# A change to a kernel

A Trainium2 kernel in raw Bass. Each change is traced through the code before it is run; then its result is given, and at the end why.

## The inputs

From the reference program:

~~~python
D_MODEL = 1024
BATCH = 1
SEQ = 256
DEPTH = 1
PLE_DIM = 256
MIX_WIDTH = D_MODEL
HG_WIDTH = D_MODEL // 2
HG_HEADS = 4
HG_DK = HG_WIDTH // HG_HEADS
HG_DV = HG_WIDTH // HG_HEADS
HG_CHUNK = 64
SB_WIDTH = MIX_WIDTH - HG_WIDTH
SB_HEADS = 8
SB_DH = SB_WIDTH // SB_HEADS
SB_BLOCK = 128
D_FF = -(-8 * D_MODEL // (3 * 256)) * 256
IN_COLS = 4 * HG_WIDTH + 3 * SB_WIDTH
EPS = 1e-6
D_MIX = D_MODEL
D_LRU = D_MIX // 2
LRU_HEADS = 8
LRU_HEAD_DIM = D_LRU // LRU_HEADS
CONV_WIDTH = 4
LRU_C = 8.0
D_GLA = D_MIX - D_LRU
GLA_HEADS = 4
GLA_DV = D_GLA // GLA_HEADS
GLA_DK = GLA_DV // 2
GLA_GATE_RANK = 16
GLA_GATE_NORM = 16.0
GLA_CHUNK = 64
N_GROUPS = 4
EXPERTS_PER_GROUP = 8
N_EXPERTS = N_GROUPS * EXPERTS_PER_GROUP
TOP_K = 2
D_EXPERT = D_MODEL // 2
MOE_BLOCK = 256
D_IN_PROJ = 2 * D_LRU + 2 * GLA_HEADS * GLA_DK + 2 * D_GLA + GLA_GATE_RANK
_drawn_inputs = setup_inputs
def setup_inputs(seed=0):
    out = dict(first_inputs(seed))
    for name, value in second_inputs(seed + 1).items():
        if name != "x":
            out[name + "_2"] = value
    return out
def setup_inputs(seed=0):
    import zlib
    import numpy as np
    out = dict(_drawn_inputs(seed))
    spreads = {}
    factors = {'conv_b_2': 3.393,
     'lru_br_2': 23.312,
     'lru_bi_2': 7.56,
     'gla_ba_2': 8.0,
     'b_coarse_2': 28.581,
     'b_fine_2': 8.0}
    for name, (base, spread) in spreads.items():
        noise = np.random.default_rng([zlib.crc32(name.encode()), seed]).standard_normal(out[name].shape)
        drawn = base * np.exp(spread * noise) if base else spread * noise
        out[name] = __import__('jax').numpy.asarray(drawn.astype(out[name].dtype))
    for name, factor in factors.items():
        out[name] = (out[name] * factor).astype(out[name].dtype)
    return out
~~~

## The kernel

This version passes the check below. Parts that the changes do not touch are left out, as marked.

~~~python
from contextlib import ExitStack
import concourse.bass as bass
from concourse import mybir
F32 = mybir.dt.float32
F32R = mybir.dt.float32r
I32 = mybir.dt.int32
U32 = mybir.dt.uint32
ALU = mybir.AluOpType
ACT = mybir.ActivationFunctionType
AX = mybir.AxisListType
P = 128
EPS = 1e-6
# ... lines 13 to 15 left out
def build_program(nc, d, out):
    T, D = d["x"].shape[1:]
    KT = D // P
    TT = T // P
# ... lines 20 to 36 left out
    NG = d["w_coarse_2"].shape[2]
    EPG = NE // NG
    TOPK = 2
    SLOTS = TOPK * T
    WIN = 32
# ... lines 42 to 45 left out
    assert (T, D, DE, NE) == (256, 1024, 512, 32) and HW == 512
    ctx = ExitStack()
    with ctx:
        def sb(name, shape, dt=F32):
            return ctx.enter_context(nc.sbuf_tensor(name, shape, dt))
        shared, sqs, outs = {}, 0, 0
        for n, (norm, sq_pairs, out_tiles) in enumerate((
# ... lines 53 to 61 left out
        for layers in ((("proj1", IN1 // 512), ("proj2", IN2 // 512)),
                       (("wout1", D // 512), ("pgate", D // 512), ("wout2", D // 512))):
# ... lines 64 to 85 left out
        for engine, steps in (
                ("act_a", (("gain_ready", 1), ("x_hi", 8), ("hT_ready", 4), ("vec_ready", 2), ("pT_ready", 1), ("lb_ready", 2),
                           ("csig_ready", 1), ("hg_sig", 4), ("vtok_ready", 4),
                           ("half_kept", 2 * (levels - 1)), ("a_ready", 8),
                           ("pp_out", 4))),
# ... lines 91 to 97 stand in the diff
                           ("sx_ready", 8), ("hg_mul", 2), ("mix_out", 4),
                           ("h1_ready", 4), ("r_sq", 1), ("yss", 1), ("h2_ready", 4),
                           ("h3_ready", 4))),
                ("dve_b", (("gs_ready", 1), ("lam_v", 3), ("conv0", 8), ("gs2_ready", 1), ("conv1", 8), ("ls_ready", 1),
                           ("b64_ready", 8), ("b256_ready", 2), ("la_ready", 4), ("gi_ready", 1),
# ... lines 103 to 105 left out
                           ("cs_ready", 1), ("a_set", 1), ("dm_ready", 1), ("counts_in", 1),
# ... lines 107 to 121 left out
        def sem(name):
            name, _ = shared.get(name, (name, 0))
            if name not in sems:
                sems[name] = ctx.enter_context(nc.semaphore(name))
            return sems[name]
        def with_float32r(name, shape):
            at = -(-nc.sbuf_base // 32) * 32
            plain = sb(name, shape)
            return plain, nc.alloc_sbuf_tensor_at(name + "_r", shape, F32R, offset=at)
# ... lines 131 to 156 left out
        ident = sb("ident", [P, P])
# ... lines 158 to 179 left out
        VO, at = {}, 0
        for name, n in VROWS:
            VO[name] = at
            at += n
        NV = at
        def v(name, k=0):
            return vec[:, VO[name] + k:VO[name] + k + 1]
        bank = [ctx.enter_context(nc.psum_tensor(f"bank{i}", [P, 512], F32)) for i in range(4)]
        acc = ctx.enter_context(nc.psum_tensor("acc", [P, 4, 512], F32))
        bank += [acc[:, i, :] for i in range(4)]
# ... lines 190 to 204 left out
        def upto(name, value=1):
            _, before = shared.get(name, (name, 0))
            return sem(name), value + before
# ... lines 208 to 212 left out
        wout1 = ("wout1", d["w_out"][0], D // 256, (2, 3), (4, 5, 9, 10), None, SRC_LO)
        pgate = ("pgate", d["ple_gate"][0], D // 256, (2, 3), (6, 7, 8, 9), (2, 3), SRC_LO)
        proj2 = ("proj2", d["w_in_2"][0], IN2 // 256, (0, 1), (10, 4, 6, 7), (0, 1), SRC_HI)
        wout2 = ("wout2", d["w_out_2"][0], D // 256, (2, 3), (5, 8, 9, 11), (2, 3), SRC_LO)
# ... lines 217 to 224 left out
        def proj2_load(sp, c):
# ... lines 226 to 228 left out
            at = PROJ2_ORDER[c] * 256
            sp.dma_start(slot[proj2[3][j]].rearrange("p (k n) -> p k n", k=KT),
                         proj2[1].rearrange("(k p) n -> p k n", p=P)[:, :, at:at + 256]
# ... lines 232 to 244 left out
        def act_hi(act, layer, i, j):
            name, sl, parts = layer[0], layer[3], layer[4]
            act.wait_ge(*upto(f"{name}_full{j}", i * 16 + 16))
            for h in range(2):
                c = slice(h * HALF, (h + 1) * HALF)
                act.activation(slot_r[parts[2 * j]][:, c], slot[sl[j]][:, c], ACT.Copy
                               ).then_inc(sem(f"{name}_hi{j}"), 1)
        def dve_lo(dve, layer, i, j):
            name, sl, parts = layer[0], layer[3], layer[4]
            for h in range(2):
                c = slice(h * HALF, (h + 1) * HALF)
                dve.wait_ge(*upto(f"{name}_hi{j}", i * 2 + (h + 1)))
                dve.tensor_tensor(slot_r[parts[2 * j + 1]][:, c], slot[sl[j]][:, c],
                                  slot_r[parts[2 * j]][:, c].bitcast(F32), ALU.subtract
# ... lines 259 to 265 left out
        def act_dense(act, layer, dst, func=ACT.Copy):
# ... lines 267 to 282 left out
        def act_source(act, name, src, at, ready):
            for b in range(4):
                ready(b)
                act.activation(tile(R24_r[:, at[0]:at[0] + KT * T], 2 * b, 2), tile(src, 2 * b, 2),
                               ACT.Copy).then_inc(sem(f"{name}_src_hi"), 1)
        def dve_source(dve, name, src, at):
            for b in range(4):
                dve.wait_ge(*upto(f"{name}_src_hi", b + 1))
                dve.tensor_tensor(tile(R24_r[:, at[1]:at[1] + KT * T], 2 * b, 2),
                                  tile(src, 2 * b, 2),
                                  tile(R24_r[:, at[0]:at[0] + KT * T], 2 * b, 2).bitcast(F32),
                                  ALU.subtract).then_inc(sem(f"{name}_src_lo"), 1)
        def pe_chunk(pe, b, parts, at, name, ready=None):
            w_hi, w_lo = slot_r[parts[0]], slot_r[parts[1]]
            x_hi, x_lo = (R24_r[:, a:a + KT * T] for a in at)
            for t in range(2):
                for k in range(KT):
                    if ready and t == 0:
                        ready(k)
                    c = slice(k * 256 + t * P, k * 256 + (t + 1) * P)
# ... lines 303 to 307 left out
        def pe_dense(pe, layer, ready):
            name, n, parts, bk, at = layer[0], layer[2], layer[4], layer[5], layer[6]
# ... lines 310 to 318 left out
        def rms_of(name):
            at = {"nsb": T, "npost": 2 * T, "nfpost": 2 * T}.get(name, 0)
# ... lines 321 to 323 left out
        def act_root(act, name, src, width):
            act.wait_ge(*upto(f"{name}_ss"))
            act.activation(rms_of(name), src, ACT.Sqrt, bias=epsc[:, :],
                           scale=1.0 / width).then_inc(sem(f"{name}_rms"), 1)
# ... lines 328 to 342 left out
        def dve_rinv(dve, name):
            dve.wait_ge(*upto(f"{name}_rms"))
            dve.reciprocal(rms_of(name), rms_of(name)).then_inc(sem(f"{name}_rinv"), 1)
# ... lines 346 to 356 left out
        og_rms, og_scale = rms[:, 0:T], acc[:, :, 0:T]
# ... lines 358 to 383 left out
        rt = V4
        rs = vrow[:, 96:P]
# ... lines 386 to 388 left out
        iot = p_tok
# ... lines 390 to 396 left out
        h2_hi, h2_lo = R24_r[:, 0:KT * T], R24_r[:, KT * T:2 * KT * T]
# ... lines 398 to 411 left out
        slot_diag = [S4[:, 512 + n * P:512 + (n + 1) * P] for n in range(4)]
# ... lines 413 to 458 left out
        def _(sp):
# ... lines 460 to 567 left out
            sp.dma_start(bcf[:, 0:NG], d["b_coarse_2"]).then_inc(sem("rw_in"), 16)
            sp.dma_start(bcf[:, NG:NL], d["b_fine_2"]).then_inc(sem("rw_in"), 16)
            sp_rest(sp, wout2)
            def expert_part(name, e, par):
                at, w = {"wg": (0, "w_gate_2"), "wu": (1, "w_up_2"), "wd": (2, "w_down_2")}[name]
# ... lines 573 to 596 left out
            sp.wait_ge(*upto("xtok_done", 4))
# ... lines 598 to 624 left out
        def _(pool):
            pool.memset(ones[:, :], 1.0).then_inc(sem("ones_set"), 1)
            pool.memset(ident[:, :], 0.0).then_inc(sem("c0"), 1)
# ... lines 628 to 749 left out
            def expert(i, par):
                windows = pool.value_load(tbl[0:1, bass.ds(i * NBUF + (NW_AT + par), 1)],
                                          min_val=0, max_val=NWIN)
                with pool.If(windows > 0):
# ... lines 754 to 757 left out
                    def gather(w, first=False):
                        at = nc.s_assert_within(
# ... lines 760 to 764 left out
                        for n, (k0, k1) in enumerate(((0, 5), (5, KT))):
                            pool.tensor_copy(xw[:, k0 * WIN:k1 * WIN].rearrange("p (k s) -> p k s", s=WIN),
                                             xs_view[n][:, :, bass.ds(at, WIN)]).then_inc(sem("xw"), 1)
# ... lines 768 to 777 left out
        def _(act):
# ... lines 779 to 789 left out
            act.activation(vec[:, 0:KT], bank[4][:, 0:KT], ACT.Copy).then_inc(sem("gain_ready"), 1)
            act.wait_ge(*upto("gain_ready"))
            for k in range(KT):
                act.wait_ge(*upto("xT_done", k // 2 + 1))
                act.activation(tile(R24_r, k), bank[XT_BANKS[k // 2]][:, (k % 2) * T:(k % 2 + 1) * T],
                               ACT.Copy, scale=v("attn_pre_norm", k)).then_inc(sem("x_hi"), 1)
# ... lines 796 to 806 left out
            act.activation(vec[:, KT:NV], bank[4][:, P + KT:P + NV], ACT.Copy).then_inc(sem("vec_ready"), 1)
# ... lines 808 to 810 left out
            act.activation(rms_of("n1"), bank[7][:, 0:T], ACT.Sqrt, bias=epsc[:, :],
                           scale=1.0 / D).then_inc(sem("n1_rms"), 1)
# ... lines 813 to 818 left out
            act.activation(pT[:, :], bank[5][:, :], ACT.Copy).then_inc(sem("pT_ready"), 1)
# ... lines 820 to 842 left out
            def soft(n):
                step, part = n // 2, slice(n % 2 * 1536, n % 2 * 1536 + 1536)
# ... lines 845 to 865 left out
            for li in range(len(ALL_LEVELS) - 1):
# ... lines 867 to 877 left out
                act.activation(blocks(level_k(li + 1), L)[:, :, L:2 * L],
                               blocks(level_k(li), L)[:, :, L:2 * L], ACT.Copy
# ... lines 880 to 883 left out
            act.activation(mod_row(0), bank[ADA_BANK[0]][:, :], ACT.Copy).then_inc(sem("ada_row"), 1)
            act_first(act, wout1)
            for h in range(SB_HEADS):
                act.wait_ge(*upto("sx_ready", h + 1))
                act.activation(zb[:, h * 384:(h + 1) * 384], zb[:, h * 384:(h + 1) * 384], ACT.Exp
# ... lines 889 to 892 left out
            for b in range(2):
                act.wait_ge(*upto("hg_mul", b + 1))
                act.activation(tile(R24_r, 2 * b, 2), tile(mixin, 2 * b, 2), ACT.Copy
                               ).then_inc(sem("wout1_src_hi"), 1)
            for b in range(2):
                act.wait_ge(*upto("osb_done", b + 1))
                for m in range(2):
                    k = 2 * b + m
                    act.activation(tile(R24_r, HT + k), bank[2 + b][:, m * T:(m + 1) * T], ACT.Copy,
                                   scale=v("sb_out_norm", k)).then_inc(sem("wout1_src_hi"), 1)
# ... lines 903 to 908 left out
            act.activation(slot_r[6], slot[0], ACT.Copy).then_inc(sem("gate_hi"), 1)
            act.wait_ge(*upto("up_full", 16))
            act.activation(slot_r[8], slot[1], ACT.Copy).then_inc(sem("up_hi"), 1)
# ... lines 912 to 921 left out
            act_root(act, "npost", bank[6][:, 0:T], D)
            for b in range(4):
                act.wait_ge(*upto("h1_ready", b + 1))
                for k in range(2 * b, 2 * b + 2):
                    act.activation(tile(R24_r[:, SRC_HI[0]:SRC_HI[0] + KT * T], k), tile(hT, k), ACT.Copy,
                                   scale=v("ffn_pre_norm", k)).then_inc(sem("ffn_src_hi"), 1)
                act_square(act, "nffn", b, tile(hT, 2 * b, 2), uT)
            act_root(act, "nffn", bank[7][:, 0:T], D)
            def ffn_parts(i, last):
                act.wait_ge(*upto("gate_done", i + 1))
                if not last:
                    act.wait_ge(*upto("gate_full", i * 16 + 32))
                    act.activation(slot_r[6], slot[0], ACT.Copy).then_inc(sem("gate_hi"), 1)
# ... lines 935 to 938 left out
                act.activation(slot_r[10], slot[4], ACT.Copy).then_inc(sem("down_hi"), 1)
                act.wait_ge(*upto("hid_ready", i + 1))
                act.activation(T4_r[:, 0:512], S4[:, 512:1024], ACT.Copy).then_inc(sem("hid_hi"), 1)
                if not last:
                    act.wait_ge(*upto("up_full", i * 16 + 32))
                    act.wait_ge(*upto("up_done", i + 1))
                    act.activation(slot_r[8], slot[1], ACT.Copy).then_inc(sem("up_hi"), 1)
# ... lines 946 to 955 left out
            act.activation(rms_of("nfpost"), rms_of("nfpost"), ACT.Sqrt, bias=epsc[:, :],
                           scale=1.0 / D).then_inc(sem("nfpost_rms"), 1)
            for b in range(4):
                act.wait_ge(*upto("pp_done", b + 1))
                act.activation(tile(xk, 2 * b, 2), bank[PP_BANKS[b]][:, :], ACT.Copy
# ... lines 961 to 985 left out
            act_root(act, "nmix2", bank[7][:, 0:T], D)
# ... lines 987 to 990 left out
            for b in range(1, ADA_B):
                act.wait_ge(*upto("ada_summed", b))
                act.activation(mod_row(b), bank[ADA_BANK[b]][:, :], ACT.Copy).then_inc(sem("ada_row"), 1)
            def proj2_out(c):
                i, j = divmod(c, 2)
                at, func = PROJ2_ORDER[c], ACT.Silu if PROJ2_ORDER[c] >= 8 else ACT.Copy
                act.activation(tile(projR, 2 * at, 2), bank[j][:, :], func
# ... lines 998 to 1008 left out
            act.activation(glr[:, :], bank[4][0:GATE_RANK, 0:T], ACT.Copy).then_inc(sem("glr_out"), 1)
# ... lines 1010 to 1017 left out
            act.activation(lsx[:, 512:1024], lsx[:, 512:1024], ACT.Exp, scale=-1.0
# ... lines 1019 to 1024 left out
            act.activation(e2[0], b64, ACT.Exp, scale=IG).then_inc(sem("ge_ready"), 1)
            act.activation(e2[1], b64, ACT.Exp, scale=-IG).then_inc(sem("ge_ready"), 1)
            for n in range(2):
                act.wait_ge(*upto("gd_ready", 2 * n + 2))
                act.activation(er[n], er[n], ACT.Exp, scale=IG).then_inc(sem("ge_ready"), 1)
            proj2_step(4)
            for n, (b0, dst, bias) in enumerate(((2, T4, "lru_br_2"), (4, G4, "lru_bi_2"))):
# ... lines 1032 to 1037 left out
            act.activation(A8, T4[:, :], ACT.Exp).then_inc(sem("lru_a"), 1)
            act.wait_ge(*upto("conv1", 8))
            act.activation(th, T4[:, :], ACT.Tanh, scale=-1.0).then_inc(sem("lru_th"), 1)
            proj2_step(6)
            for t in range(TT):
                act.wait_ge(*upto("gv_done", t + 1))
                act.activation(GV[:, t * HW:(t + 1) * HW], bank[4 + t][:, :], ACT.Copy
# ... lines 1045 to 1050 left out
            for b in range(2):
                act.wait_ge(*upto("gelu_in", b + 1))
                act.activation(tile(gel, 2 * b, 2), tile(gel, 2 * b, 2), ACT.Tanh,
                               scale=SQRT_2_OVER_PI).then_inc(sem("gelu_tanh"), 1)
            for b in range(2):
# ... lines 1056 to 1058 left out
                act.activation(tile(XC, 2 * b, 2), bank[2 + b][:, :], ACT.Copy).then_inc(sem("og_out"), 1)
# ... lines 1060 to 1066 left out
            act.activation(og_rms, bank[6][:, T:2 * T], ACT.Sqrt, bias=epsc[:, :], scale=1.0 / P
                           ).then_inc(sem("og_rms"), 1)
# ... lines 1069 to 1071 left out
            def wout2_hi(b):
                act.wait_ge(*upto("mix2_ready", max(1, b)))
                act.activation(tile(R24_r, 2 * b, 2), tile(mixin, 2 * b, 2), ACT.Copy
# ... lines 1075 to 1081 left out
            for j in range(2):
                act.wait_ge(*upto(f"wout2_done{j}", 1))
                act_hi(act, wout2, 1, j)
            for b in range(4):
                act.wait_ge(*upto("x2_ready", 2 * b + 2))
                act_square(act, "nffn2", b, tile(hT, 2 * b, 2), xk)
# ... lines 1088 to 1110 stand in the diff
                act.wait_ge(*upto("xs_done", k + 1))
                act.activation(xs_tile(k), bank[k % 2][:, :], ACT.Identity, scale=gain_x[:, k:k + 1],
                               bias=shift_x[:, k:k + 1]).then_inc(sem("xs_out"), 1)
            act.wait_ge(*upto("tbl_ready"))
            def expert(i, par):
                windows = act.value_load(tbl[0:1, bass.ds(i * NBUF + (NW_AT + par), 1)],
                                         min_val=0, max_val=NWIN)
                with act.If(windows > 0):
                    before = act.value_load(tbl[0:1, bass.ds(i * NBUF + (WB_AT + par), 1)],
                                            min_val=0, max_val=MAXWIN)
                    def window(now):
# ... lines 1122 to 1125 left out
                        act.activation(
                            hidT.rearrange("p (c s) -> p c s", c=2),
                            bank[2][:, 0:T].rearrange("p (c s) -> p c s", c=2)
                            [:, :, 2 * WIN:P], ACT.Copy).then_inc(sem("ht_out"), 1)
                        act.wait_ge(*upto("y_scaled", now))
                        act.activation(yp_hi, yb, ACT.Copy).then_inc(sem("yp_hi"), 1)
# ... lines 1132 to 1142 left out
            for t in range(TT):
                act.activation(scrap[:, t * D:(t + 1) * D].rearrange("p (g n) -> p g n", g=4),
                               acc[:, :, t * 256:(t + 1) * 256], ACT.Square,
                               accum_out=rs[:, 20 + t:21 + t]).then_inc(sem("fin_ss"), 1)
            act.wait_ge(*upto("fin_ss", TT))
            act.activation(rs[:, 22:22 + TT], rs[:, 20:20 + TT], ACT.Sqrt, bias=epsc[:, :],
                           scale=1.0 / D).then_inc(sem("fin_rms"), 1)
        @block.tensor
        def _(pe):
# ... lines 1152 to 1154 left out
            pe.transpose(bank[4][:, 0:KT], vrow[0:KT, :], ident[0:KT, 0:KT]).then_inc(sem("gT_done"), 1)
            pe.wait_ge(*upto("x_in", 16))
            for b in range(4):
                for k in range(2):
                    for t in range(TT):
                        mm = pe.transpose(bank[XT_BANKS[b]][:, k * T + t * P:k * T + (t + 1) * P],
                                          x_tok[:, t * D + (2 * b + k) * P:t * D + (2 * b + k + 1) * P],
                                          ident[:, :])
# ... lines 1163 to 1179 left out
            pe.transpose(bank[4][:, P:P + NV], vrow[0:NV, :], ident[0:NV, 0:NV])
            pe.transpose(bank[4][:, 2 * P:2 * P + 6 * KT], brow[0:6 * KT, :], ident[0:6 * KT, 0:6 * KT]
# ... lines 1182 to 1191 left out
            for k in range(PLE // P):
                for t in range(TT):
                    mm = pe.transpose(bank[5][:, k * T + t * P:k * T + (t + 1) * P],
                                      p_tok[:, t * PLE + k * P:t * PLE + (k + 1) * P], ident[:, :])
# ... lines 1196 to 1205 left out
            for n, first in enumerate((8, 24)):
                for t in range(TT):
                    if n:
                        pe.wait_ge(*upto("vtok_ready", t + 1))
                    for c in range(4):
                        mm = pe.transpose(bank[2 + t][:, c * P:(c + 1) * P],
                                          half(projR, first + c, t), ident[:, :])
                    mm.then_inc(sem("vtok_done"), 1)
            pe.wait_ge(*upto("vtok_ready", 2 * TT))
            for h in range(SB_HEADS):
                if h >= 4:
                    pe.wait_ge(*upto("z_out", h - 3))
                r = slice((h % 2) * 64, (h % 2) * 64 + 64)
# ... lines 1219 to 1232 left out
            for li, L in enumerate(ALL_LEVELS):
# ... lines 1234 to 1250 left out
            def mod(b):
                pe.wait_ge(*upto("ada_row", b + 1))
                for c in range(4):
                    mm = pe.transpose(bank[ADA_BANK[b]][:, c * P:(c + 1) * P],
                                      mod_row(b)[:, c * P:(c + 1) * P], ident[:, :])
# ... lines 1256 to 1291 left out
            def wout1_chunk(i, j, first=False):
# ... lines 1293 to 1296 left out
                for t in range(2):
                    for k in range(KT):
                        if first and t == 0:
                            pe.wait_ge(*upto("wout1_src_lo", k // 2 + 1 if k < HT else k - 1))
                        c = slice(k * 256 + t * P, k * 256 + (t + 1) * P)
# ... lines 1302 to 1322 left out
            def down(i, first, last):
                pe.wait_ge(*upto("down_lo", i + 1))
                pe.wait_ge(*upto("hid_lo", i + 1))
                for k in range(2):
                    x_hi, x_lo = T4_r[:, k * T:(k + 1) * T], T4_r[:, 512 + k * T:512 + (k + 1) * T]
                    for m in range(KT):
                        o = bank[2 + m // 2][:, (m % 2) * T:(m % 2 + 1) * T]
                        c = slice(k * D + m * P, k * D + (m + 1) * P)
# ... lines 1331 to 1356 left out
            for b in range(4):
                if PP_BANKS[b] == 2:
                    pe.wait_ge(*upto("nfpost_out", 2))
                for m in range(2):
                    for k in range(PLE // P):
                        mm = pe.matmul(bank[PP_BANKS[b]][:, m * T:(m + 1) * T],
                                       slot[5][:, k * D + (2 * b + m) * P:k * D + (2 * b + m + 1) * P],
# ... lines 1364 to 1406 left out
            def gla_scores(n, L):
# ... lines 1408 to 1410 left out
                for h in range(GLA_HEADS):
                    r = slice((h % 2) * 64, (h % 2) * 64 + 64)
                    for t in range(TT):
# ... lines 1414 to 1416 left out
                        at = (h // 2) * T
                        mm = pe.matmul(bank[6 + h % 2][:, at + t * P:at + (t + 1) * P],
                                       k2[n % 2][r, at + kt * P:at + (kt + 1) * P],
                                       q2[n % 2][r, at + qt * P:at + (qt + 1) * P],
# ... lines 1421 to 1431 left out
            for t in range(TT):
                for c in range(4):
                    mm = pe.transpose(bank[4 + t][:, c * P:(c + 1) * P], half(projR, 12 + c, t),
                                      ident[:, :])
# ... lines 1436 to 1439 left out
            for h in range(GLA_HEADS):
                o = bank[2 + h // 2][:, (h % 2) * T:(h % 2 + 1) * T]
                v0, v1 = (GV[:, t * HW + h * P:t * HW + (h + 1) * P] for t in range(TT))
                at = (h % 2) * 512 + (h // 2) * T
                pe.matmul(o[:, 0:P], v0, S4[:, at:at + P], start=True, stop=True)
                xat = (h % 2) * T + (h // 2) * P
                pe.matmul(o[:, P:T], v0, SX2[:, xat:xat + P], start=True, stop=False)
                mm = pe.matmul(o[:, P:T], v1, S4[:, at + P:at + T], start=False, stop=True)
# ... lines 1448 to 1459 left out
            for h in range(GLA_HEADS):
                mm = pe.matmul(og_scale[:, h, :], pick[h * 32:(h + 1) * 32, :],
                               og_rms[h * 32:(h + 1) * 32, :], start=True, stop=True)
            mm.then_inc(sem("og_rows"), 1)
            def wout2_half(j, ks):
                w_hi, w_lo = (slot_r[n] for n in wout2[4][2 * j:2 * j + 2])
                for t in range(2):
                    for k in ks:
                        if t == 0:
                            pe.wait_ge(*upto("wout2_src_lo", k // 2 + 1))
                        c = slice(k * 256 + t * P, k * 256 + (t + 1) * P)
# ... lines 1471 to 1495 left out
            def token_sums(b):
                for k in range(2 * b, 2 * b + 2):
                    for t in range(TT):
                        mm = pe.matmul(acc[:, b, t * T + (k % 2) * P:t * T + (k % 2 + 1) * P],
                                       half(hT, k, t), ident[:, :],
                                       start=(k % 2 == 0 and t == 0), stop=True,
                                       skip_group_check=True)
                mm.then_inc(sem("xtok_done"), 1)
# ... lines 1504 to 1527 left out
            A0, A1 = rt[:, TA:TA + NE], rt[:, TA + NE:TA + 2 * NE]
            pe.matmul(bank[1][0:NE, 3 * NE:3 * NE + 1], A0, ones[:, 0:1], start=True, stop=False)
            pe.matmul(bank[1][0:NE, 3 * NE:3 * NE + 1], A1, ones[:, 0:1], start=False, stop=True)
            pe.matmul(bank[1][:, 0:NE], tri_lt[:, :], A0, start=True, stop=True)
            pe.matmul(bank[1][:, NE:2 * NE], ones[:, 0:P], A0, start=True, stop=False)
            pe.matmul(bank[1][:, NE:2 * NE], tri_lt[:, :], A1, start=False, stop=True)
            pe.matmul(bank[1][:, 2 * NE:3 * NE], ones[:, 0:P], A0, start=True, stop=False)
# ... lines 1535 to 1540 stand in the diff
                return pe.matmul(bank[k % 2][:, :], h2_lo[:, c], Psel_r[:, t, :], start=False,
                                 stop=(t == TT - 1))
            pe.wait_ge(*upto("psel_ready", 1))
            pe.wait_ge(*upto("h2lo", 1))
            gather(0, 0)
            gather(1, 0)
            pe.wait_ge(*upto("psel_ready", TT))
            pe.wait_ge(*upto("h2lo", TT))
            for k in range(KT):
                if k == 3:
                    pe.wait_ge(*upto("counts_set", 3))
                    pe.matmul(bank[2][0:NE, 0:3], tri_lt[0:NE, 0:NE], counts3, start=True, stop=True
                              ).then_inc(sem("before_done"), 1)
                if k == 6:
                    pe.wait_ge(*upto("perm_set", 2))
                    pe.matmul(bank[3][:, 0:NV5 * NO + 1], ones[0:NE, 0:P], permv, start=True, stop=True
                              ).then_inc(sem("table_done"), 1)
                if k >= 2:
# ... lines 1559 to 1565 stand in the diff
                mm = pe.matmul(bank[2 + n // 4][:, (n % 4) * P:(n % 4 + 1) * P], ones[:, 0:P],
                               slot_diag[n], start=True, stop=True)
            mm.then_inc(sem("slot_rows"), 1)
            def combine(last=False):
                for t in range(TT):
                    for part in (yp_hi, yp_lo):
                        for g in range(P // WIN):
                            band = slice(g * WIN, (g + 1) * WIN)
# ... lines 1574 to 1578 left out
            def expert(i, par):
# ... lines 1580 to 1582 left out
                with pe.If(windows > 0):
                    before = pe.value_load(tbl[0:1, bass.ds(i * NBUF + (WB_AT + par), 1)],
                                           min_val=0, max_val=MAXWIN)
                    def window(w, now):
# ... lines 1587 to 1602 left out
                        for c in range(2):
                            mm = pe.transpose(bank[2][:, c * P:(c + 1) * P], hidw[:, c:2 * P:2],
                                              ident[:, :])
# ... lines 1606 to 1609 left out
                        for f in range(DE // P):
                            at = (f % 2) * 2 * WIN + (f // 2) * WIN
                            for g in range(4):
                                mm = pe.matmul(
                                    bank[3][g * WIN:(g + 1) * WIN, 0:T], hidT[:, at:at + WIN],
                                    down[:, f * D + g * 256:f * D + (g + 1) * 256],
# ... lines 1616 to 1630 left out
        def _(dve):
            signal_free(dve, "dve")
            dve.wait_ge(*upto("gain_ready"))
            for k in range(KT):
                dve.wait_ge(*upto("x_hi", k // 2 * 2 + 2))
                dve.scalar_tensor_tensor(
# ... lines 1637 to 1639 left out
                    op0=ALU.mult, op1=ALU.subtract).then_inc(sem("x_lo"), 1)
# ... lines 1641 to 1643 left out
            dve.tensor_tensor(small[:, 0:4], vec[:, g:g + HT], vec[:, g + HT:g + 2 * HT],
                              ALU.subtract).then_inc(sem("lbd_ready"), 1)
            dve.wait_ge(*upto("n1_rms"))
            dve.reciprocal(rms_of("n1"), rms_of("n1")).then_inc(sem("n1_rinv"), 1)
# ... lines 1648 to 1736 left out
            for li in range(len(LEVELS)):
                grow(li)
                collect(li + 1, 2 * (li % 2), li)
                if li == 6:
                    dve.wait_ge(*upto("sp", 6))
                    for n in range(2):
                        c = slice(n * 1536, (n + 1) * 1536)
# ... lines 1744 to 1759 left out
            for h in range(SB_HEADS):
                c = slice(h * 384, (h + 1) * 384)
# ... lines 1762 to 1780 left out
            for b in range(2):
                dve.wait_ge(*upto("wout1_src_hi", 4 + 2 * b))
                for m in range(2):
                    k = 2 * b + m
                    dve.scalar_tensor_tensor(
                        out=tile(R24_r[:, KT * T:2 * KT * T], HT + k), in0=bank[2 + b][:, m * T:(m + 1) * T],
                        scalar=v("sb_out_norm", k), in1=tile(R24_r, HT + k).bitcast(F32),
                        op0=ALU.mult, op1=ALU.subtract).then_inc(sem("wout1_src_lo"), 1)
# ... lines 1789 to 1834 left out
            def ffn_source(b):
                for k in range(2 * b, 2 * b + 2):
                    dve.wait_ge(*upto("ffn_src_hi", k + 1))
                    dve.scalar_tensor_tensor(out=tile(src_lo, k), in0=tile(hT, k),
                                             scalar=v("ffn_pre_norm", k), in1=tile(src_hi, k).bitcast(F32),
                                             op0=ALU.mult, op1=ALU.subtract).then_inc(sem("ffn_src_lo"), 1)
# ... lines 1841 to 1846 left out
            def ada_mac(m, a, z):
# ... lines 1848 to 1852 left out
                else:
                    dve.wait_ge(*upto("ada_mac", m - 1))
                    ins = dve.scalar_tensor_tensor(out=total, in0=raw, scalar=c, in1=total,
# ... lines 1856 to 1947 left out
            def proj2_source(b):
                for k in range(2 * b, 2 * b + 2):
                    dve.wait_ge(*upto("proj2_src_hi", k + 1))
                    dve.scalar_tensor_tensor(out=tile(src_lo, k), in0=tile(uT, k), scalar=modT[:, k:k + 1],
                                             in1=tile(src_hi, k).bitcast(F32), op0=ALU.add,
                                             op1=ALU.subtract).then_inc(sem("proj2_src_lo"), 1)
# ... lines 1954 to 1977 left out
            dve.scalar_tensor_tensor(out=ls, in0=ls, scalar=0.0, in1=lsx[:, 512:1024], op0=ALU.min,
                                     op1=ALU.subtract).then_inc(sem("ls_ready"), 1)
# ... lines 1980 to 1990 left out
            for n, L in enumerate((64, P)):
                bv, ev = blocks(b256, L), blocks(er[n], L)
                ref = bv[:, :, L - 1:L].to_broadcast([P, 512 // (2 * L), L])
                dve.tensor_tensor(ev[:, :, 0:L], ref, bv[:, :, 0:L], ALU.subtract
                                  ).then_inc(sem("gd_ready"), 1)
                dve.tensor_tensor(ev[:, :, L:2 * L], bv[:, :, L:2 * L], ref, ALU.subtract
# ... lines 1997 to 2070 left out
            dve.wait_ge(*upto("og_rms"))
            dve.reciprocal(og_rms, og_rms).then_inc(sem("og_rinv"), 1)
            dve_lo(dve, wout2, 0, 1)
            def wout2_lo(b):
                dst = tile(T4_r, 2 * b, 2) if b < 2 else tile(R24_r, KT + 2 * b, 2)
                dve.wait_ge(*upto("wout2_src_hi", b + 1))
                dve.tensor_tensor(dst, tile(mixin, 2 * b, 2), tile(R24_r, 2 * b, 2).bitcast(F32),
                                  ALU.subtract).then_inc(sem("wout2_src_lo"), 1)
# ... lines 2079 to 2136 left out
            def step(ins):
                ins.then_inc(sem("route"), 1)
                steps[0] += 1
                dve.wait_ge(*upto("route", steps[0]))
            def tab(at, n=NE):
                return rt[:, at:at + TT * n].rearrange("p (t n) -> p t n", t=TT)
            def val(i):
                return rs[:, i * TT:(i + 1) * TT]
            def over(i, n):
                return val(i).unsqueeze(2).to_broadcast([P, TT, n])
# ... lines 2147 to 2152 left out
            dve.reciprocal(val(9), val(9)).then_inc(sem("nffn2_rinv"), 1)
            dve.wait_ge(*upto("nffn2_rinv"))
            dve.wait_ge(*upto("crow_out"))
            for t in range(TT):
                dve.scalar_tensor_tensor(out=lgv[:, t, :], in0=bank[t][:, 0:NL], scalar=rs[:, 18 + t:19 + t],
                                         in1=crow, op0=ALU.mult, op1=ALU.add).then_inc(sem("lg_out"), 1)
            dve.wait_ge(*upto("lg_out", TT))
            step(dve.tensor_reduce(val(0), lgv[:, :, 0:NG], AX.X, ALU.max))
            dve.tensor_tensor(tab(0, NG), lgv[:, :, 0:NG], over(0, NG), ALU.subtract
                              ).then_inc(sem("cs_ready"), 1)
            step(dve.tensor_tensor(tab(64, NG), lgv[:, :, 0:NG], over(0, NG), ALU.is_equal))
            def first_of(eq, iota, dst, n, i, same=ALU.is_equal):
                step(dve.scalar_tensor_tensor(out=eq, in0=eq, scalar=-1000.0, in1=iota,
                                              op0=ALU.mult, op1=ALU.add))
                step(dve.tensor_reduce(val(i), eq, AX.X, ALU.min))
                step(dve.tensor_tensor(dst, eq, over(i, n), same))
            first_of(tab(64, NG), ic, tab(128, NG), NG, 1, ALU.not_equal)
            others = tab(128, NG).unsqueeze(3).to_broadcast([P, TT, NG, EPG])
            step(dve.scalar_tensor_tensor(
                out=tab(192).rearrange("p t (g e) -> p t g e", e=EPG), in0=others, scalar=NEG_BIG,
                in1=lgv[:, :, NG:NL].rearrange("p t (g e) -> p t g e", e=EPG),
                op0=ALU.mult, op1=ALU.add))
            step(dve.tensor_reduce(val(5), tab(192), AX.X, ALU.max))
            step(dve.tensor_tensor(tab(256), tab(192), over(5, NE), ALU.is_equal))
            first_of(tab(256), ie, tab(TA1), NE, 1)
            step(dve.scalar_tensor_tensor(out=tab(192), in0=tab(TA1), scalar=2 * NEG_BIG,
                                          in1=tab(192), op0=ALU.mult, op1=ALU.add))
            step(dve.tensor_reduce(val(6), tab(192), AX.X, ALU.max))
            step(dve.tensor_tensor(tab(256), tab(192), over(6, NE), ALU.is_equal))
            first_of(tab(256), ie, tab(TA2), NE, 1)
            dve.tensor_tensor(tab(TA), tab(TA1), tab(TA2), ALU.add).then_inc(sem("a_set"), 1)
            dve.tensor_tensor(val(4), val(6), val(5), ALU.subtract).then_inc(sem("dm_ready"), 1)
            dve.wait_ge(*upto("ec_ready"))
            step(dve.tensor_reduce(val(2), tab(0, NG), AX.X, ALU.add))
            step(dve.reciprocal(val(2), val(2)))
            for t in range(TT):
                c = slice(t * D, (t + 1) * D)
                dve.wait_ge(*upto("h2tok", t + 1))
                dve.scalar_tensor_tensor(out=h2_lo[:, c].rearrange("p (g n) -> p g n", g=4),
# ... lines 2192 to 2202 stand in the diff
            dve.wait_ge(*upto("base_zero"))
            dve.tensor_copy(evals[:, 2:3], bank[1][0:NE, 3 * NE:3 * NE + 1]).then_inc(sem("counts_in"), 1)
            step(dve.tensor_tensor(
                tab(320), bank[1][:, 0:2 * NE].rearrange("p (t n) -> p t n", t=TT),
                base[:, 0:NE].unsqueeze(1).to_broadcast([P, TT, NE]), ALU.add))
            for c, ta in enumerate((TA1, TA2)):
                step(dve.tensor_tensor(tab(ta), tab(ta), tab(320), ALU.mult))
                step(dve.tensor_reduce(val(12 + c), tab(ta), AX.X, ALU.add))
            dve.drain().then_inc(sem("slots_set"), 1)
            for t in range(TT):
                s1, s2 = (rs[:, (12 + c) * TT + t:(12 + c) * TT + t + 1] for c in range(2))
                step(dve.tensor_scalar(Psel_r[:, t, :], iot[:, :], s1, None, ALU.is_equal))
                dve.scalar_tensor_tensor(out=Psel_r[:, t, :], in0=iot[:, :], scalar=s2,
# ... lines 2216 to 2223 left out
            step(dve.tensor_tensor(permv[:, 0:NWIN], count.to_broadcast([NE, NWIN]),
                                   iot[0:NE, 0:T:WIN], ALU.is_gt))
            step(dve.tensor_reduce(evals[:, 3:4], permv[:, 0:NWIN], AX.X, ALU.add))
            dve.tensor_tensor(counts3[:, 2:3], evals[:, 3:4], kept, ALU.max
                              ).then_inc(sem("counts_set"), 1)
# ... lines 2229 to 2234 stand in the diff
            step(dve.scalar_tensor_tensor(out=ordkey, in0=counts3[:, 1:2], scalar=-1000.0,
                                          in1=bank[2][0:NE, 1:2], op0=ALU.mult, op1=ALU.add))
            step(dve.tensor_scalar(perm, iot[0:NE, 0:NO], 1000.0, ordkey, ALU.subtract, ALU.is_equal))
            dve.wait_ge(*upto("evals_set", 3))
            dve.tensor_copy(permv[:, NV5 * NO:NV5 * NO + 1], counts3[:, 2:3]).then_inc(sem("perm_set"), 1)
# ... lines 2240 to 2245 left out
            def by_rank(at):
                return bank[3][:, at:at + NO].unsqueeze(2).to_broadcast([P, NO, NWIN])
# ... lines 2248 to 2250 left out
            step(dve.tensor_tensor(past.rearrange("p (e w) -> p e w", w=NWIN), inside, by_rank(COUNT),
                                   ALU.is_ge))
            step(dve.tensor_tensor(row.rearrange("p (e w) -> p e w", w=NWIN), inside, by_rank(START),
# ... lines 2254 to 2265 left out
            def expert(i, par):
                windows = dve.value_load(tbl[0:1, bass.ds(i * NBUF + (NW_AT + par), 1)],
                                         min_val=0, max_val=NWIN)
                with dve.If(windows > 0):
                    before = dve.value_load(tbl[0:1, bass.ds(i * NBUF + (WB_AT + par), 1)],
                                            min_val=0, max_val=MAXWIN)
                    def window(w, now):
# ... lines 2273 to 2296 left out
                        dve.tensor_tensor(yp_lo, yb, yp_hi.bitcast(F32), ALU.subtract
# ... lines 2298 to 2309 left out
            dve.reciprocal(rs[:, 22:22 + TT], rs[:, 22:22 + TT]).then_inc(sem("fin_rinv"), 1)
            dve.wait_ge(*upto("fin_rinv"))
            for t in range(TT):
                dve.scalar_tensor_tensor(
                    out=y_out[:, t * D:(t + 1) * D].rearrange("p (g n) -> p g n", g=4),
                    in0=acc[:, :, t * 256:(t + 1) * 256], scalar=rs[:, 22 + t:23 + t],
# ... lines 2316 to 2339 left out
~~~

## The check

Each version is built for the chip and then run in the instruction-level simulator with its race detector on. The run must end, and the outputs must be finite and agree with the reference within bounds. A version can fail by a data race, a semaphore race, a deadlock, NaN or inf, wrong values, a read of memory that it has not written, or a refusal by the build. The simulator fills memory that was never written with NaN and refuses most reads of bytes that still belong to an earlier tile. The race detector takes semaphore waits and drains, with what follows from them, as order. Queue order serves between TensorE's matmuls and transposes, except in the row-tile case below; on another engine it does not order a compute instruction's write after an earlier compute instruction's read, whatever the distance. It also counts as data races, when nothing orders them, two engines on one PSUM bank and 32-partition quadrant, reads included; two matmuls from different row tiles of one tiling mode into one bank and quadrant; and two Pool instructions in which different Q7 cores both read or both write the same 16 partitions, the cores being counted from each operand's start partition. A wait on an engine's compute instruction covers its earlier compute instructions. Most reads of SBUF or PSUM bytes last written under another tensor's name are refused, padding included.

## Change 1, to the kernel above

~~~diff
--- before.py
+++ after.py
@@ -91,7 +91,7 @@
                 ("act_b", (("lam", 3), ("glr_out", 1), ("ga", 5), ("ge_ready", 4),
                            ("lgate_out", 8), ("lru_a", 1), ("lru_th", 1), ("gv_out", 2),
                            ("lru_root", 1), ("gelu_tanh", 2), ("og_out", 2), ("og_sq", 2),
-                           ("og_rms", 1), ("h2tok", 2), ("ec_ready", 1),
+                           ("og_rms", 1), ("ec_ready", 1), ("h2tok", 2),
                            ("e21_ready", 1), ("xs_out", 8))),
                 ("dve_a", (("x_lo", 8), ("lbd_ready", 1), ("csil_ready", 1), ("crep_ready", 8), ("f_ready", 4),
                            ("q_ready", 1), ("k_ready", 4), ("hgate_ready", 4), ("z_out", 8),
@@ -1088,23 +1088,22 @@
             act.wait_ge(*upto("nffn2_ss"))
             act.activation(rs[:, 18:18 + TT], bank[0][:, 64:64 + TT], ACT.Sqrt, bias=epsc[:, :],
                            scale=1.0 / D).then_inc(sem("nffn2_rms"), 1)
-            act.wait_ge(*upto("nffn2_rinv"))
+            act.wait_ge(*upto("cs_ready"))
+            act.activation(rt[:, 0:TT * NG], rt[:, 0:TT * NG], ACT.Exp).then_inc(sem("ec_ready"), 1)
             act.wait_ge(*upto("xtok_done", 4))
             for t in range(TT):
                 act.activation(h2_hi[:, t * D:(t + 1) * D].rearrange("p (g n) -> p g n", g=4),
                                acc[:, :, t * T:(t + 1) * T], ACT.Copy, scale=rs[:, 18 + t:19 + t]
                                ).then_inc(sem("h2tok"), 1)
-            act.wait_ge(*upto("cs_ready"))
-            act.activation(rt[:, 0:TT * NG], rt[:, 0:TT * NG], ACT.Exp).then_inc(sem("ec_ready"), 1)
             act.wait_ge(*upto("dm_ready"))
             act.activation(rs[:, 8:8 + TT], rs[:, 8:8 + TT], ACT.Exp).then_inc(sem("e21_ready"), 1)
             act.wait_ge(*upto("gt2_rows"))
             act.activation(gt2band, bank[2][:, 0:256], ACT.Copy).then_inc(sem("gt2_band"), 1)
             act.wait_ge(*upto("slots_set"))
-            for n, at in enumerate((12, 13, 7, 8)):
+            for n in range(2):
                 for t in range(TT):
                     act.activation(slot_diag[n * TT + t], ident[:, :],
-                                   ACT.Copy, scale=rs[:, at * TT + t:at * TT + t + 1]
+                                   ACT.Copy, scale=rs[:, (12 + n) * TT + t:(12 + n) * TT + t + 1]
                                    ).then_inc(sem("slot_diag"), 1)
             act.wait_ge(*upto("mx_ready", 3))
             for k in range(KT):
@@ -1535,6 +1534,8 @@
             pe.matmul(bank[1][:, 2 * NE:3 * NE], ones[:, 0:P], A1, start=False, stop=True
                       ).then_inc(sem("rank_done"), 1)
             pe.wait_ge(*upto("gt2_band"))
+            for n in range(6):
+                pe.matmul(bank[3][:, :], ident[:, :], iot[:, :], start=True, stop=True)
             def gather(k, t):
                 c = slice(t * D + k, (t + 1) * D, KT)
                 pe.matmul(bank[k % 2][:, :], h2_hi[:, c], Psel_r[:, t, :], start=(t == 0), stop=False)
@@ -1559,7 +1560,8 @@
                     pe.wait_ge(*upto("xs_out", k - 1))
                     gather(k, 0)
                 gather(k, 1).then_inc(sem("xs_done"), 1)
-            pe.wait_ge(*upto("slot_diag", 4 * TT))
+            pe.wait_ge(*upto("slot_diag", 2 * TT))
+            pe.wait_ge(*upto("weight_diag", 2 * TT))
             pe.wait_ge(*upto("tbl_ready"))
             pe.wait_ge(*upto("slot_ix"))
             for n in range(4 * TT):
@@ -2192,11 +2194,6 @@
                                          in0=acc[:, :, t * T:(t + 1) * T], scalar=rs[:, 18 + t:19 + t],
                                          in1=h2_hi[:, c].bitcast(F32).rearrange("p (g n) -> p g n", g=4),
                                          op0=ALU.mult, op1=ALU.subtract).then_inc(sem("h2lo"), 1)
-            dve.wait_ge(*upto("e21_ready"))
-            step(dve.tensor_scalar(val(7), val(4), 1.0, None, ALU.add))
-            step(dve.reciprocal(val(7), val(7)))
-            step(dve.tensor_tensor(val(7), val(7), val(2), ALU.mult))
-            step(dve.tensor_tensor(val(8), val(7), val(4), ALU.mult))
             dve.wait_ge(*upto("rank_done"))
             step(dve.tensor_tensor_scan(base[:, 1:NE + 1], ones[:, 0:NE], bank[1][:, 2 * NE:3 * NE], 0.0,
                                         ALU.mult, ALU.add))
@@ -2229,6 +2226,16 @@
             dve.wait_ge(*upto("counts_set", 3))
             dve.tensor_copy(evals[:, 3:4], counts3[:, 2:3]).then_inc(sem("evals_set"), 1)
             dve.memset(hidw[0:2 * WIN, :], 0.0)
+            dve.wait_ge(*upto("e21_ready"))
+            step(dve.tensor_scalar(val(7), val(4), 1.0, None, ALU.add))
+            step(dve.reciprocal(val(7), val(7)))
+            step(dve.tensor_tensor(val(7), val(7), val(2), ALU.mult))
+            step(dve.tensor_tensor(val(8), val(7), val(4), ALU.mult))
+            for n in range(2):
+                for t in range(TT):
+                    dve.tensor_scalar(slot_diag[(2 + n) * TT + t], ident[:, :],
+                                      rs[:, (7 + n) * TT + t:(7 + n) * TT + t + 1], None, ALU.mult
+                                      ).then_inc(sem("weight_diag"), 1)
             dve.wait_ge(*upto("before_done"))
             dve.tensor_copy(evals[:, 1:2], bank[2][0:NE, 0:1]).then_inc(sem("evals_set"), 1)
             dve.tensor_copy(evals[:, 4:5], bank[2][0:NE, 2:3]).then_inc(sem("evals_set"), 1)
~~~

### Trace

1. The hunks, in order.
- H1: in the `act_b` list, `ec_ready` (1) now stands before `h2tok` (2). This alters their offsets on the shared semaphore.
- H2: ScalarE loses `wait nffn2_rinv`. The `cs_ready` wait and the Exp on `rt[:, 0:TT*NG]` move ahead of the `h2_hi` copies. The `slot_diag` loop shrinks from columns (12, 13, 7, 8) to (12, 13), writing `slot_diag[0..3]` only.
- H3: six matmuls `ident.T @ iot` into all of `bank[3]`, placed after `wait gt2_band`.
- H4: TensorE waits `slot_diag` 4 and `weight_diag` 4 instead of `slot_diag` 8.
- H5: VectorE loses `wait e21_ready` and four steps on `val(7)`, `val(8)` before `wait rank_done`.
- H6: that block returns after the `hidw` memset, followed by four `tensor_scalar` writes of `slot_diag[4..7]` on the new semaphore `weight_diag`.

2. H1: do the offsets match the new order? `upto` adds `before` to the value. Call the total up to `og_rms` B. ScalarE now increments B+1 (`ec_ready`), B+2 and B+3 (`h2tok`), B+4 (`e21_ready`), then eight `xs_out`. The list gives the same sequence. VectorE waits `ec_ready` = B+1, then `h2tok` 1 and 2 = B+2, B+3, and later B+4. Every value has one meaning.

3. H2: is the scale `rs[:, 18+t]` still read after the reciprocal? `val(9)` is `rs[:, 18:20]`. VectorE runs `reciprocal(val(9), val(9)).then_inc(nffn2_rinv)`, then `dve.wait_ge(nffn2_rinv)`, and only afterwards the subtract that increments `cs_ready`. ScalarE waits `cs_ready` before the Exp, which precedes the `h2_hi` copies. The reciprocal is complete by then.

4. H2: can the earlier wait form a cycle? `cs_ready` needs `crow_out` and the logits in `bank[t][:, 0:NL]`. The passing code already has ScalarE wait `cs_ready` with only the `h2_hi` copies in between. A cycle would need the logits to depend on `h2tok`. The printed `h2tok` wait on VectorE stands after `ec_ready`. TensorE lines 1504 to 1527 are left out. The Exp touches `rt[:, 0:8]`, which the `cs_ready` instruction writes, and `tab(0, NG)` is read only after `wait ec_ready`.

5. H2, the diagonals: n = 0, 1 and t = 0, 1 read `rs` columns 24, 25, 26, 27, which are `val(12)` and `val(13)`. These are written before `dve.drain().then_inc(slots_set)`, and ScalarE waits `slots_set`. Four increments meet H4's wait of 2·TT = 4.

6. H5, the waits removed: only `e21_ready`, plus the `route` self-waits, which `steps[0]` recounts. `val(4)` is `rs[:, 8:10]`, which ScalarE rewrites with Exp. Between the old and new positions the printed VectorE lines touch `rs` columns 24 to 27 and not 8, 9 or 14 to 17. Lines 2216 to 2223 are left out. The scan's new predecessor is the `h2lo` write, and the scan reads `ones` and `bank[1]`, so it shares nothing with it.

7. H5: did `e21_ready` also keep engines apart on PSUM? It covered ScalarE's instructions up to B+4. The reads of `acc` by the `h2_hi` copies matter here. For t = 0, VectorE reads `acc[:, :, 0:256]` after `h2tok` 1 while ScalarE's t = 1 copy may read the same banks. That pairing does not come from this change, since the loop and its values t+1 are untouched. Whether a wait in it is stronger is not settled by the printed lines. The removed wait stood after both reads and did not order them. ScalarE's `bank[0][:, 64:66]` read precedes B+1, so it stays covered.

8. H6: data order. `wait e21_ready` precedes the read of `val(4)`. `val(2)` was finished by a `step`. Each of the four steps waits on `route`, so columns 14, 15, 16, 17 are final before the pointer-scalar reads at (n, t) = (0,0), (0,1), (1,0), (1,1). The operands are SBUF fp32, and `tensor_scalar` with a `[P,1]` scalar and `None` is the form used for `Psel_r`. There is no cycle: past the `h2_hi` copies, which VectorE has already waited for through `h2tok`, `e21_ready` needs only `dm_ready`, incremented earlier on VectorE.

9. H6: the index. The printed definition is `range(4)`, yet the passing code indexes up to 7 and TensorE loops `range(4 * TT)`. So the left-out lines from 413 must extend the list, and where entries 4 to 7 lie is not printed. Under the old code ScalarE wrote them after `slots_set`. VectorE now writes them after its own drain. Earlier ScalarE accesses are covered by `e21_ready` up to B+4. Earlier TensorE accesses are covered by `rank_done`. The ScalarE instructions not covered are the `gt2band` copy, which reads `bank[2]` and writes `gt2band`, the copies into `slot_diag[0..3]` and the `xs_out` ones. VectorE's predecessor is `memset(hidw[0:2*WIN])`, followed by `route` waits that cover it.

10. H4: `weight_diag` is absent from the printed lists. `sem` allocates it on first use and `upto` gives offset 0, so the value is 4 after four increments. VectorE issues them before `wait before_done`, which TensorE increments at k = 3 after `counts_set` 3. The TensorE wait comes after k = 7, so there is no cycle. One more semaphore is small against the 256 per core that the Trainium skill page "Trainium Kernel Development and Optimization" gives, of which some are reserved.

11. H3, shapes: `ident` is [128, 128] fp32. `iot = p_tok` holds TT·PLE = 512 columns, as `Psel_r[:, t, :]` against `iot[:, :]` with SLOTS = 512 confirms. The output fills one 512-column bank. `iot` is an alias of `p_tok`, so the name matches.

12. H3: has TensorE seen `iot` written? The writer is in left-out lines. TensorE has no printed earlier read of it under the iota contents. It has waited `gt2_band`, which follows B+4 and so `dm_ready`, and it has consumed `A0`, `A1` from VectorE. VectorE's `first_of` uses `ic` and `ie` before `a_set`, and reads `iot` later with no printed wait after `slots_set`. That points to the write being covered on VectorE earlier, though the deciding wait is not printed.

13. H3: who else is on `bank[3]`? Earlier readers are ScalarE's `og_out` copy of `bank[2 + b]` and the `wout2` outputs in banks (2, 3). `x2_ready` 8 precedes ScalarE's `nffn2` work, which precedes `gt2_band`, so those reads are ordered before the new writes. The next writer is the k = 6 matmul with `start=True`, in TensorE queue order with full 128-row matmuls ahead of it. That matmul has 32 rows, a different tiling from the new ones. The Trainium skill page "PSUM — Partial Sum Buffer" says `first_mm` clears the bank's bits and overwrites, so columns 0 to NV5·NO hold the table. `by_rank` reads only those columns. The `slot_rows` matmuls for n = 4 to 7 then rewrite all 512 columns with `start=True`. `gt2band` comes from `bank[2]`. No printed data lives in `bank[3]` across the six matmuls.

14. Weighing. The offsets, counts and moved blocks close on printed lines: `dve.wait_ge(nffn2_rinv)` before `cs_ready`, `wait e21_ready` before the moved block, and counts of 4 and 4. The riskiest new access is the six matmuls writing `bank[3]` and reading `iot`. `pe.wait_ge(*upto("gt2_band"))` closes the bank side, and the `iot` writer is not printed. No fault follows from the printed lines, so the forecast is a pass.

Verdict before the run: it passes the check (chance of passing: 77 in 100).

### Result

The version failed with a data race.

~~~text
PsumBankConflict: PSUM bank conflict (core 0): DVE READ(acc) and the earlier Activation READ(acc) both use PSUM bank 4, partitions 0-31, and nothing orders them: the earlier instruction is Activation instruction #322 and engine DVE is only synchronized with Activation instructions through #321.
Prior Instruction I-1426 : ACT Activation out=[dt.float32r@R24_r_51_set+1024:[[6144, 128], [1, 1024]]] in=[dt.float32@acc_set+256:[[2048, 128], [512, 4], [1, 256]], 0, dt.float32@vrow_set+115:[[128, 128], [1, 1]], 0] func=ActivationFunctionType.Copy  update:S[act_b_steps]++1
Current Instruction I-5767 : DVE TensorScalarPtr wait:S[act_b_steps]>=35 out=[dt.float32r@R24_r_51_set+2048:[[6144, 128], [1, 1024]]] in=[dt.float32@acc_set:[[2048, 128], [512, 4], [1, 256]], dt.float32@vrow_set+114:[[128, 128], [1, 1]], dt.float32@R24_r_51_set:[[6144, 128], [1, 1024]]] op0=AluOpType.mult reverse0=False op1=AluOpType.subtract reverse1=False apply_transpose=False is_tensor_scalar_addr=False is_scalar_tensor_tensor=True is_tensor_tensor_scan=False negate_second_output=False  update:S[h2lo]++1
~~~

## Trying a fix

The message's DVE line is the subtract for t = 0: it reads `acc_set` from column 0 and waits `act_b_steps` for 35. Its Activation line is the `h2_hi` copy for t = 1: `acc_set+256`, scale `vrow_set+115`. The `act_b` entries through `og_rms` total 33. The old order gave `h2tok` 34 and 35 and `ec_ready` 36, so VectorE's `ec_ready` wait covered both copies. H2's move of the Exp, with H1, makes `ec_ready` 34 and `h2tok` 35 and 36. The wait for 35 now leaves the second copy unordered on bank 4; step 7 wrongly says this pairing does not come from the change. The repair must order both copies before the first subtract. Waiting `h2tok` for TT does so and keeps the Exp early. No other printed VectorE wait lies between two copies.

~~~diff
--- before.py
+++ after.py
@@ -2190,5 +2190,5 @@
             for t in range(TT):
                 c = slice(t * D, (t + 1) * D)
-                dve.wait_ge(*upto("h2tok", t + 1))
+                dve.wait_ge(*upto("h2tok", TT))
                 dve.scalar_tensor_tensor(out=h2_lo[:, c].rearrange("p (g n) -> p g n", g=4),
                                          in0=acc[:, :, t * T:(t + 1) * T], scalar=rs[:, 18 + t:19 + t],
~~~

VectorE now waits for 36 before either subtract, which covers both ScalarE reads of `acc`. The copies need only `cs_ready` and `xtok_done`, so no cycle arises, and the next increment, `e21_ready`, follows them on ScalarE. The first fault may have hidden another: the writer of `iot` before the six matmuls and the places of `slot_diag[4..7]` are not printed. Those leave some doubt, but a pass is likely. Chance of passing: 83 in 100.

The patched version passed the check.

The pass confirms the cause: with VectorE waiting for both copies the race is gone, and no second fault showed (not run on a chip). It cures the fault and keeps every hunk. "The repair must order both copies before the first subtract" is too strong: ordering the t = 1 copy after the t = 0 subtract also separates the reads.

## Why change 1 failed

The deciding rule is the check's: two engines on one PSUM bank and 32-partition quadrant need order, reads included. `acc[:, i, :]` is bank 4 + i, so each `h2_hi` copy and each `h2_lo` subtract reads banks 4 to 7. Before the change `dve.wait_ge(*upto("ec_ready"))`, ahead of the `h2lo` loop, protected them.

The Trainium skill page "PSUM — Partial Sum Buffer" reports that a ScalarE read overlapping a VectorE read of one bank and quadrant raises `PSUM_COLLISION`, even at disjoint columns, and that colliding readers mostly get wrong data. A chip is harmed whenever the two overlap (not run).

The trace in hindsight. Step 7 named the exact pair and then dismissed it: "That pairing does not come from this change, since the loop and its values t+1 are untouched." It assumed that unchanged wait lines give unchanged order. It tested only the removed `e21_ready` wait, not the kept `ec_ready` wait, whose place among ScalarE's instructions had moved.

Its next statement, "Whether a wait in it is stronger is not settled by the printed lines", is false. The loop is printed whole, and its only wait is `h2tok` at `t + 1`. `dve.wait_ge(*upto("ec_ready"))` is printed three lines above the loop, and the diff shows the Exp moving from after the `h2tok` copies to before them.

Step 2 had the new values but never set them beside the old ones, where `ec_ready` was B+3. Step 14's claim that the moved blocks close on printed lines, and its "No fault follows from the printed lines", are therefore wrong. The trace named no second fault, and the patched version showed none.

To carry over. When an incrementing instruction moves earlier on its engine, or another instruction moves from before it to after it, list what each wait on it used to cover and no longer does, even where the waiting lines are unchanged. For accesses by two engines to PSUM, reads included, compare banks and quadrants rather than columns.
